# Transformer layer with two feed-forward blocks, gated convolution and latent attention

A Trainium2 kernel in raw Bass, and a series of changes to it. Each change is traced through the code, then its result is given.

The sync engine streams weight units into the two slots of `RAW`; ACT writes a high part to `WHI`, DVE writes the remainder to `WLO`, and PE multiplies both with activations that are split the same way. PE accumulates in PSUM banks, ACT and DVE combine the halves, and GpSimd takes squares, low parts and part of the convolution. For attention, PE broadcasts the inverse key norms through `EXPAND`, DVE scales `KN` in place and writes the scaled `KROT` to `KRH`, and a loop of four trips handles two heads per trip with scores, softmax, transposed probabilities and values. Buffers are reused heavily: `QS`, `VS`, `KRH` and `EXPAND` all lie inside `U`. Counting semaphores such as `wlo_ready`, `k_scaled`, `q_static` and `o_done` order the handovers, with thresholds that are constants or are computed from the unit number or the loop index.

## The inputs

The reference program's inputs, by name, type and shape:

~~~text
x: float32 [1, 256, 2048]
positions: int32 [1, 256]
ffn1_norm: float32 [1, 2048]
ffn1_w_gate: float32 [1, 2048, 5504]
ffn1_w_up: float32 [1, 2048, 5504]
ffn1_w_down: float32 [1, 5504, 2048]
mix_norm: float32 [1, 2048]
w_in: float32 [1, 2048, 2880]
q_norm: float32 [1, 512]
w_uq: float32 [1, 512, 1536]
kv_norm: float32 [1, 256]
w_ukv: float32 [1, 256, 2048]
q_head_norm: float32 [1, 192]
k_head_norm: float32 [1, 192]
dw_kernel: float32 [1, 31, 1024]
dw_bias: float32 [1, 1024]
conv_norm: float32 [1, 1024]
w_out: float32 [1, 2048, 2048]
ffn2_norm: float32 [1, 2048]
ffn2_w_gate: float32 [1, 2048, 5504]
ffn2_w_up: float32 [1, 2048, 5504]
ffn2_w_down: float32 [1, 5504, 2048]
final_norm: float32 [1, 2048]
~~~

## The kernel

This version passes the check below. Parts that the changes do not touch are left out, as marked.

~~~python
import concourse.bass as bass
import concourse.mybir as mybir
import numpy as np
from concourse.alu_op_type import AluOpType as ALU
from contextlib import ExitStack
F32, F32R, I32 = mybir.dt.float32, mybir.dt.float32r, mybir.dt.int32
ACT = mybir.ActivationFunctionType
AX = mybir.AxisListType
ds = bass.ds
P = 128
TOK = 256
TB = TOK // P
DM = 2048
DT = DM // P
FF = 5504
CONV = 1024
CT = CONV // P
TAPS = 31
PAD = TAPS // 2
HEADS, NOPE, ROPE, VD = 8, 128, 64, 128
QK = NOPE + ROPE
QR, KVR = 512, 256
EPS = 1e-6
SCALE = QK ** -0.5
KC = 4
UNIT = 2048
PARTS = [(0, 16), (16, 16), (32, 11)]
TWO_PI = 2 * np.pi
MAGIC = 1.5 * 2.0 ** 23
def pi_chunks():
    left, out = TWO_PI, []
    for grid in (2.0 ** -9, 2.0 ** -21, 2.0 ** -33, 2.0 ** -45):
        c = np.floor(left / grid) * grid
        out.append(float(c))
        left -= c
    return out
GAIN_ROWS = [("ffn1_norm", 16), ("mix_norm", 16), ("ffn2_norm", 16), ("final_norm", 16), ("conv_norm", 8),
# ... lines 38 to 42 left out
G_QN, G_KN, G_QR, G_KR = _r, _r + 1, _r + 2, _r + 3
GAINS = _r + 4
FULL_PAIRS = [n // 2 for _, n in PARTS]
PAIR_COUNT = [(n + 1) // 2 for _, n in PARTS]
DOWN_UNITS = [(n + KC - 1) // KC for _, n in PARTS]
PART_UNITS = [KC * PAIR_COUNT[i] + 4 * DOWN_UNITS[i] for i in range(3)]
PART_GROUPS = [PAIR_COUNT[i] + 4 for i in range(3)]
FFN_UNITS, FFN_GROUPS, FFN_PAIRS = sum(PART_UNITS), sum(PART_GROUPS), sum(PAIR_COUNT)
MIX_UNITS, MIX_GROUPS = 48, 17
GLU_PAIRS = CT // 2
def build_layer(nc, io):
    stack = ExitStack()
    with stack:
        def sb(name, shape, dt=F32):
            return stack.enter_context(nc.sbuf_tensor(name, shape, dt))
        def sem(name):
            return stack.enter_context(nc.semaphore(name))
        X = sb("X", [P, DT, TOK])
        XN = sb("XN", [P, DT, 2 * TOK], F32R)
        H = sb("H", [P, 18, 2 * TOK], F32R)
        RAW = sb("RAW", [P, 2, UNIT])
        WHI = sb("WHI", [P, 2, UNIT], F32R)
        WLO = sb("WLO", [P, 2, UNIT], F32R)
        TOKS = sb("TOKS", [P, TB, DM])
        LOSUM = sb("LOSUM", [P, 4, TOK])
        SUM = sb("SUM", [P, 4, TOK])
        GATE = sb("GATE", [P, 2, TOK])
        HID = sb("HID", [P, 2, TOK])
        RINV = sb("RINV", [P, TOK])
        RINV2 = sb("RINV2", [P, TOK])
        ROOT = sb("ROOT", [P, TOK])
        SQ = sb("SQ", [P, 2, TOK])
        SQT = sb("SQT", [P, 2, TOK])
        U = sb("U", [P, CT, TOK + 2 * PAD])
        Y = sb("Y", [P, CT, TOK])
        KN = sb("KN", [P, HEADS, TOK])
        V = sb("V", [P, TB, HEADS * VD])
        KROT = sb("KROT", [P, TOK])
        KPSQ = sb("KPSQ", [ROPE, TOK])
        COS = sb("COS", [P, TOK])
        SIN = sb("SIN", [P, TOK])
        TAPW = sb("TAPW", [P, CT * TAPS])
        GAIN = sb("GAIN", [P, GAINS])
        IDENT = sb("IDENT", [P, P])
        ONES = sb("ONES", [P, P])
        SEL = sb("SEL", [P, HEADS, HEADS])
        EPST = sb("EPST", [P, 1])
        FREQ = sb("FREQ", [P, 4])
        QKG = sb("QKG", [P, 1])
        QSTAT = sb("QSTAT", [P, 4, 2 * HEADS])
        QRMS = sb("QRMS", [P, 2, 2 * HEADS])
        SMALL = sb("SMALL", [P, 2, 4, TB])
        YSTAT = sb("YSTAT", [P, 2, TB])
        PS = stack.enter_context(nc.psum_tensor("PS", [P, 8, 512], F32))
        QN = TOKS[:, 0, :].rearrange("p (t n) -> p t n", t=8)
        QROT = TOKS[:, 1, 0:1024].rearrange("p (t n) -> p t n", t=4)
        SQB = TOKS[:, 1, 1024:2048].rearrange("p (t n) -> p t n", t=4)
        U_flat = U[:, :, :].rearrange("p t n -> p (t n)")
        KRH = U_flat[:, 0:1024].rearrange("p (t n) -> p t n", t=4)
        QS = U_flat[:, 1024:1536].rearrange("p (e n) -> p e n", e=2)
        VS = U_flat[:, 1536:2048].rearrange("p (e k n) -> p e k n", e=2, k=2)
        EXPAND = U_flat[0:HEADS, 1024:2048]
        QRS = [RINV, KROT]
        PB = LOSUM[:, :, :].rearrange("p (e b) n -> p e b n", e=2)
        PN = SUM[:, :, :].rearrange("p (e b) n -> p e b n", e=2)
        PT = [GATE, HID]
        YG = KN[:, 0:4, :]
        KG, KSW = GATE[:, 0, :], GATE[:, 1, :]
        KRINV = GATE[0:HEADS, 1, :]
        GROWS = SUM[0:GAINS, 0, 0:P]
        TAPR = V[0:TAPS, 0, :]
        HALVES = FREQ[:, 2:4]
        TAB = Y
        sem_raw = [sem("raw_loaded_0"), sem("raw_loaded_1")]
        names = """whi_ready wlo_ready units_used banks_free losum_ready scaled gate_ready hid_ready
# ... lines 118 to 120 left out
            u_ready conv_dve conv_pool kv_scaled kv_normed kv_hi kv_lo kpe_gained kpe_moved kpe_mixed krot_ready kpe_sq
            zq_scaled zq_normed zq_hi zq_lo hsq_ready hstat_done kroot_ready krinv_ready kbcast_done
            k_scaled qstat_copied qstat_sum qroot_ready qrinv_ready qscale_ready qkg_ready qrot_gained qrot_moved
            qrot_mixed qrot_ready q_static v_static qr_static qr_zeroed scores_done max_ready bias_ready exp_ready den_ready
            probs_ready probs_turned probsT_ready o_done o_hi_ready o_lo_ready y_scaled y_silu a_hi_ready
            a_lo_ready y_gained y_turned y_copied y_scaled_out stored""".split()
        S = {n: sem(n) for n in names}
        (whi_ready, wlo_ready, units_used, banks_free, losum_ready, scaled, gate_ready, hid_ready,
# ... lines 129 to 132 left out
         kpe_mixed, krot_ready, kpe_sq, zq_scaled, zq_normed, zq_hi, zq_lo, hsq_ready, hstat_done,
         kroot_ready, krinv_ready, kbcast_done, k_scaled, qstat_copied, qstat_sum, qroot_ready, qrinv_ready,
         qscale_ready, qkg_ready, qrot_gained, qrot_moved, qrot_mixed, qrot_ready, q_static, v_static, qr_static, qr_zeroed,
         scores_done, max_ready, bias_ready, exp_ready, den_ready, probs_ready, probs_turned, probsT_ready, o_done,
         o_hi_ready, o_lo_ready, y_scaled, y_silu, a_hi_ready, a_lo_ready, y_gained, y_turned, y_copied, y_scaled_out,
         stored) = (S[n] for n in names)
        MIX_N, MIX_G, MIX_X = FFN_UNITS, FFN_GROUPS, 4 + 12
        FFN_N, FFN_G, FFN_X = [0, MIX_N + MIX_UNITS], [0, MIX_G + MIX_GROUPS], [4, MIX_X + 4]
        WO_N, WO_G = MIX_N + 32, MIX_G + 13
        KV_G, ZQ_G, V_G, K_G, Q_G, R_G = (MIX_G + i for i in (4, 5, 6, 7, 9, 11))
        ST_FFN1, ST_MIX, ST_KV, ST_ZQ, ST_CONV, ST_FFN2, ST_OUT = range(7)
        SQ_STEPS = [8, 8, 1, 2, 4, 8, 8]
        SQ_END = [sum(SQ_STEPS[:i + 1]) for i in range(7)]
        STAT_BANK = [4 - 4 * (g % 2) for g in FFN_G]
        ROPE_STEPS = 41
        def part_start(f, p):
            return (FFN_N[f] + sum(PART_UNITS[:p]), FFN_G[f] + sum(PART_GROUPS[:p]),
                    f * FFN_PAIRS + sum(PAIR_COUNT[:p]), FFN_X[f] + 4 * p)
        def over(r, n):
            return r.unsqueeze(1).broadcast_to([r.shape[0], n, TOK])
        def f32(a):
            return a.bitcast(F32)
        def gain(name, t):
            return GAIN[:, GAIN_AT[name] + t:GAIN_AT[name] + t + 1]
        def loads_by(n, c, uq_units):
            return n * 16 + (32 - 16 * (c % 2) + 32 * uq_units)
        CONV_DVE, CONV_POOL = [0, 2, 4, 5, 6], [1, 3, 7]
        DVE_STEPS, POOL_STEPS = TAPS + 1, 2 * TAPS - 1
        CONV_DVE_END, CONV_POOL_END = DVE_STEPS * len(CONV_DVE), POOL_STEPS * len(CONV_POOL)
        def window_of(t, k):
            return U[:, t, k:k + TOK], TAPW[:, t * TAPS + k:t * TAPS + k + 1]
        block = stack.enter_context(nc.Block())
        @block.sync
        def _(sp):
            slot_free_at = sp.alloc_register("slot_free_at")
            def load(n, c, pieces):
                if not (isinstance(n, int) and n < 2):
                    free_at = n - 1
                    if not isinstance(n, int):
                        sp.reg_mov(slot_free_at, free_at)
                        free_at = slot_free_at
                        sp.wait_ge(wlo_ready, 1)
                    sp.wait_ge(wlo_ready, free_at)
                for dst, src in pieces:
                    sp.dma_start(dst, src).then_inc(sem_raw[c % 2], 16)
            def slot(c, kc, w):
                return RAW[:, c % 2, 0:kc * w].rearrange("p (k w) -> p k w", w=w)
            def load_two(n, c, k0, wa, ca, wb, cb, w):
                v = slot(c, KC, 2 * w)
                load(n, c, [(v[:, :, 0:w], wa[:, k0:k0 + KC, ds(ca, w)]),
                            (v[:, :, w:2 * w], wb[:, k0:k0 + KC, ds(cb, w)])])
            def load_one(n, c, k0, kc, wa, ca, w):
                v, h = slot(c, kc, w), kc // 2
                load(n, c, [(v[:, 0:h, :], wa[:, k0:k0 + h, ds(ca, w)]),
                            (v[:, h:kc, :], wa[:, k0 + h:k0 + kc, ds(ca, w)])])
            def rows(w):
                return w[0].rearrange("(k p) n -> p k n", p=P)
            def ffn(f):
                wg, wu, wd = (rows(io[f"ffn{f + 1}_w_{s}"]) for s in ("gate", "up", "down"))
                for p, (t0, nt) in enumerate(PARTS):
                    n, du = part_start(f, p)[0], DOWN_UNITS[p]
                    def pair(q, at, w=2 * P):
                        for c in range(KC):
                            col = q * (2 * P) + t0 * P
                            load_two(at + c, c, KC * c, wg, col, wu, col, w)
                    pair(0, n)
                    pair(1, n + KC)
                    with sp.Fori(1, FULL_PAIRS[p] // 2) as i:
                        for e in range(2):
                            pair(i * 2 + e, i * (2 * KC) + (n + e * KC))
                    for q in range(FULL_PAIRS[p] // 2 * 2, PAIR_COUNT[p]):
                        pair(q, n + KC * q, P * min(2, nt - 2 * q))
                    n += KC * PAIR_COUNT[p]
                    with sp.Fori(0, 2) as i:
                        for e in range(2):
                            for u in range(du):
# ... lines 209 to 218 left out
            for c in range(KC):
                load_one(MIX_N + 16 + c, c, KC * c, KC, w_in, 2 * CONV + QR, KVR + ROPE)
            for c in range(KC):
                load_one(MIX_N + 20 + c, c, KC * c, KC, w_in, 2 * CONV, QR)
            for n, s in ((24, 1), (26, 0)):
                for c in range(2):
                    v = RAW[:, c, 0:1024].rearrange("p (k h d) -> p k h d", k=2, d=P)
                    load(MIX_N + n + c, c, [(v[:, k], w_kv[:, k, s, 4 * c:4 * c + 4]) for k in range(2)])
            for n, d0, d in ((28, 0, NOPE), (30, NOPE, ROPE)):
                for c in range(2):
                    v = RAW[:, c, 0:KC * 4 * d].rearrange("p (k h d) -> p k h d", k=KC, d=d)
                    load(MIX_N + n + c, c, [(v[:, k], w_q[:, k, 4 * c:4 * c + 4, d0:d0 + d]) for k in range(KC)])
            with sp.Fori(0, 2) as i:
                for e in range(2):
                    for u, k0 in enumerate((8, 12, 0, 4)):
# ... lines 234 to 236 left out
            for b in range(TB):
                sp.wait_ge(y_scaled_out, b + 1)
                sp.dma_start(y_dram[:, b, :], TOKS[:, b, :]).then_inc(stored, 16)
            sp.wait_ge(stored, 16 * TB)
        @block.gpsimd
        def _(pool):
            done = {"term": 0, "added": 0}
            def square(a, first):
                if first:
                    pool.tensor_tensor(SQ[:], a, a, ALU.mult).then_inc(sq_added, 1)
                else:
                    pool.wait_ge(sq_added, done["added"])
                    pool.tensor_tensor(SQT[:], a, a, ALU.mult).then_inc(sq_term, 1)
                    done["term"] += 1
                    pool.wait_ge(sq_term, done["term"])
                    pool.tensor_tensor(SQ[:], SQ[:], SQT[:], ALU.add).then_inc(sq_added, 1)
                done["added"] += 1
# ... lines 254 to 265 left out
            def step(ins):
                ins.then_inc(rope_step, 1)
                steps[0] += 1
                pool.wait_ge(rope_step, steps[0])
# ... lines 270 to 274 left out
            def turns(k, scale):
                step(pool.tensor_scalar(K[k], A, 1.0 / (TWO_PI * scale), MAGIC, ALU.mult, ALU.add))
                step(pool.tensor_scalar(K[k], K[k], MAGIC, None, ALU.subtract))
            def take(k, c, scale):
                step(pool.tensor_scalar(TAB[:, 6, :], K[k], chunk[c] * scale, None, ALU.mult))
                step(pool.tensor_tensor(A, A, TAB[:, 6, :], ALU.subtract))
# ... lines 281 to 304 left out
            def hidden_lo(q, tile, w=2):
                pool.wait_ge(h_hi_ready, q + 1)
                pool.tensor_tensor(H[:, ds(tile, w), TOK:], HID[:, 0:w, :], f32(H[:, ds(tile, w), 0:TOK]),
                                   ALU.subtract).then_inc(h_lo_ready, 1)
# ... lines 309 to 357 left out
            square(SUM[:, 0:2, :], True)
            pool.tensor_tensor(KPSQ[:], SUM[0:ROPE, 2, :], SUM[0:ROPE, 2, :], ALU.mult).then_inc(kpe_sq, 1)
            conv(1, 3)
            pool.wait_ge(zq_scaled, 1)
# ... lines 362 to 377 left out
        def _(act):
            uq_units = [0]
            def split(n, c, w=UNIT):
                act.wait_ge(sem_raw[c % 2], loads_by(n, c, uq_units[0]))
                if not (isinstance(n, int) and n < 2):
                    act.wait_ge(units_used, n - 1)
                act.activation(WHI[:, c % 2, 0:w], RAW[:, c % 2, 0:w], ACT.Copy).then_inc(whi_ready, 1)
            def losum(g, s, used, nt=4):
                act.wait_ge(units_used, used)
                if not (isinstance(g, int) and g < 1):
                    act.wait_ge(banks_free, g)
                act.activation(LOSUM[:, 0:nt, :], PS[:, 4 * s:4 * s + nt, TOK:], ACT.Copy).then_inc(losum_ready, 1)
            def silu(q, w=2):
                act.wait_ge(scaled, q + 1)
                act.activation(GATE[:, 0:w, :], SUM[:, 0:w, :], ACT.Silu).then_inc(gate_ready, 1)
            def hidden_hi(q, tile, w=2):
                act.wait_ge(hid_ready, q + 1)
                act.activation(H[:, ds(tile, w), 0:TOK], HID[:, 0:w, :], ACT.Copy).then_inc(h_hi_ready, 1)
            def residual_hi(m, update, name, idx):
                act.wait_ge(x_updated, update + 1)
                for t in range(4 * m, 4 * m + 4):
                    act.activation(XN[:, t, 0:TOK], X[:, t, :], ACT.Copy, scale=gain(name, t)).then_inc(x_hi_ready, 1)
            def root(st, src, dst, scale, also=None):
                act.wait_ge(stat_done, st + 1)
                if st:
                    act.wait_ge(rinv_ready, st)
                act.activation(dst, src, ACT.Sqrt, scale=scale, bias=EPST[:, 0:1]).then_inc(root_ready, 1)
            def no():
                pass
# ... lines 407 to 432 left out
            def taps_and_root():
                act.wait_ge(taps_turned, 1)
                act.activation(TAPW[:], PS[:, 6, 0:CT * TAPS], ACT.Copy).then_inc(taps_ready, 1)
                root(ST_FFN1, PS[:, 4, 0:TOK], ROOT[:], 1.0 / DM)
            def sines():
                act.wait_ge(rope_step, ROPE_STEPS)
                act.activation(SIN[:], TAB[:, 1, :], ACT.Sin).then_inc(sin_ready, 1)
                act.activation(TAB[:, 5, :], TAB[:, 1, :], ACT.Sin, scale=0.5).then_inc(sin_ready, 1)
            def window(n, jobs, w=UNIT, count=KC, skip=0):
                for c in range(skip, count):
                    split(n + c, c, w)
                    if 0 < c <= len(jobs):
                        jobs[c - 1]()
            def ffn(f, before, extra):
                for p, (_, nt) in enumerate(PARTS):
                    n, g, q0, x0 = part_start(f, p)
                    du = DOWN_UNITS[p]
                    def pair_jobs(q, g, s, used, tile, w=2):
                        return [lambda: losum(g, s, used, 2 * w), lambda: silu(q, w), lambda: hidden_hi(q, tile, w)]
# ... lines 452 to 454 left out
                    else:
                        window(n, before + [extra if p == 0 else no])
                    s0 = g % 2
                    window(n + KC, pair_jobs(q0, g, s0, n + KC, 0))
# ... lines 459 to 493 left out
            def final_copy(m, s):
                act.wait_ge(y_turned, m + 1)
                act.activation(TOKS[:, :, 4 * m * P:4 * (m + 1) * P], PS[:, 4 * s:4 * s + TB, :], ACT.Copy).then_inc(y_copied, 1)
            jobs = ffn(0, [], taps_and_root)
            def glu_jobs(j):
                def sigmoid():
                    act.wait_ge(glu_scaled, j + 1)
                    act.activation(GATE[:], SUM[:, 2:4, :], ACT.Sigmoid).then_inc(sig_ready, 1)
                return [lambda: losum(MIX_G + j, j % 2, MIX_N + KC * (j + 1)), sigmoid]
            window(MIX_N, [jobs[0], jobs[1], lambda: root(ST_MIX, PS[:, 4, 0:TOK], ROOT[:], 1.0 / DM)])
            for j in range(1, GLU_PAIRS):
                window(MIX_N + KC * j, glu_jobs(j - 1))
            window(MIX_N + 16, glu_jobs(GLU_PAIRS - 1), KC * (KVR + ROPE))
            def kv_losum():
                act.wait_ge(units_used, MIX_N + 20)
                act.wait_ge(banks_free, KV_G)
                act.activation(LOSUM[:, 0:2, :], PS[:, 0:2, TOK:], ACT.Copy).then_inc(losum_ready, 1)
                act.activation(LOSUM[0:ROPE, 2, :], PS[0:ROPE, 2, TOK:], ACT.Copy).then_inc(losum_ready, 1)
            def kpe_moves():
                act.wait_ge(kpe_gained, 1)
                h = ROPE // 2
                for dst, d0, s0, n in ((KG, ROPE, 0, ROPE), (KSW, 0, h, h), (KSW, h, 0, h),
                                       (KSW, ROPE, h, h), (KSW, ROPE + h, 0, h)):
                    act.activation(dst[d0:d0 + n, :], KG[s0:s0 + n, :], ACT.Copy).then_inc(kpe_moved, 1)
            def latent_hi(count, ready, n, dst, name):
                act.wait_ge(ready, 1)
                for t in range(n):
                    act.activation(dst[:, t, 0:TOK], SUM[:, t, :], ACT.Copy, scale=gain(name, t)).then_inc(count, 1)
# ... lines 522 to 555 left out
            for i, src in enumerate((KN[:, 0:4], KN[:, 4:8], QN[:, 0:4], QN[:, 4:8], QROT)):
                act.wait_ge(banks_free, K_G + (i + 1 if i < 4 else 6))
                if i >= 2:
                    act.wait_ge(hstat_done, i - 1)
                act.activation((SQB, SUM[:])[i % 2], src, ACT.Square).then_inc(hsq_ready, 1)
                if i == 3:
                    act.wait_ge(hstat_done, 2)
                    act.activation(ROOT[0:HEADS, :], PS[0:HEADS, 6, 0:TOK], ACT.Sqrt, scale=1.0 / QK,
                                   bias=EPST[0:HEADS, 0:1]).then_inc(kroot_ready, 1)
            act.wait_ge(banks_free, R_G + 2)
            act.activation(LOSUM[:], QROT, ACT.Copy, scale=GAIN[:, G_QR:G_QR + 1]).then_inc(qrot_gained, 1)
            act.wait_ge(qrot_gained, 1)
            act.wait_ge(hstat_done, 4)
            h = ROPE // 2
            for d in range(4):
                src = d ^ 1
                act.activation(SUM[d * h:(d + 1) * h], LOSUM[src * h:(src + 1) * h], ACT.Copy).then_inc(qrot_moved, 1)
            act.wait_ge(hstat_done, 5)
            act.activation(QSTAT[:, 0, :], PS[:, 7, 16:32], ACT.Copy).then_inc(qstat_copied, 1)
            act.wait_ge(qstat_sum, 1)
            act.activation(QSTAT[:, 2, :], QSTAT[:, 1, :], ACT.Sqrt, scale=1.0 / QK,
                           bias=EPST[:, 0:1]).then_inc(qroot_ready, 1)
            root(ST_CONV, PS[:, 5, 0:TOK], ROOT[:], 1.0 / CONV)
            act.wait_ge(conv_dve, CONV_DVE_END)
            act.wait_ge(conv_pool, CONV_POOL_END)
            act.dma_start(EXPAND, io["expand"]).then_inc(expand_loaded, 16)
            act.wait_ge(kbcast_done, 4)
            act.wait_ge(qkg_ready, 1)
            act.wait_ge(k_scaled, HEADS)
            with act.Fori(0, HEADS // 2) as i:
                for e in range(2):
                    act.wait_ge(o_done, i * 2)
                    act.activation(QS[:, e, :], QN[:, ds(i * 2 + e, 1), :], ACT.Copy,
                                   scale=QKG[:, 0:1]).then_inc(q_static, 1)
                for e in range(2):
                    r = slice(e * ROPE, (e + 1) * ROPE)
                    act.activation(QRS[e][r, :].unsqueeze(1), QROT[r, ds(i, 1), :], ACT.Copy).then_inc(qr_static, 1)
                for e in range(2):
                    act.wait_ge(bias_ready, i * 2 + (e + 1))
                    for b in range(TB):
                        act.activation(PB[:, e, b, :], PS[:, e, b * TOK:(b + 1) * TOK], ACT.Exp,
                                       bias=SMALL[:, e, 1, b:b + 1], scale=QRMS[:, 1, ds(i * 2 + (e + 8 * b), 1)],
                                       accum_out=SMALL[:, e, 2, b:b + 1]).then_inc(exp_ready, 1)
                for e in range(2):
                    act.wait_ge(probs_turned, i * 2 + (e + 1))
                    act.activation(PT[e][:], PS[:, 2 + e, :], ACT.Copy).then_inc(probsT_ready, 1)
                for e in range(2):
                    act.wait_ge(o_done, i * 2 + (e + 1))
                    act.activation(H[:, ds(i * 2 + (8 + e), 1), 0:TOK], PS[:, 4 + e, 0:TOK],
                                   ACT.Copy).then_inc(o_hi_ready, 1)
            act.wait_ge(y_scaled, 1)
            for t in range(CT):
                act.activation(Y[:, t, :], Y[:, t, :], ACT.Silu, scale=gain("conv_norm", t)).then_inc(y_silu, 1)
            act.wait_ge(y_silu, CT)
            act.activation(H[:, 0:CT, 0:TOK], Y[:], ACT.Copy).then_inc(a_hi_ready, 1)
            jobs = []
            for m in range(4):
                window(WO_N + KC * m, jobs, skip=2 if m == 0 else 0)
                jobs = [lambda m=m: losum(WO_G + m, (WO_G + m) % 2, WO_N + KC * (m + 1)),
                        lambda m=m: residual_hi(m, MIX_X + m, "ffn2_norm", 8 + m)]
            jobs = ffn(1, jobs, lambda: root(ST_FFN2, PS[:, STAT_BANK[1], 0:TOK], ROOT[:], 1.0 / DM))
            for job in jobs:
                job()
# ... lines 619 to 622 left out
        def _(dve):
            def split(n, c, w=UNIT):
                dve.wait_ge(whi_ready, n + 1)
                dve.tensor_tensor(WLO[:, c % 2, 0:w], RAW[:, c % 2, 0:w], f32(WHI[:, c % 2, 0:w]),
                                  ALU.subtract).then_inc(wlo_ready, 1)
            def window(n, jobs, w=UNIT, skip=0):
                for c in range(skip, KC):
                    split(n + c, c, w)
                    if 0 < c <= len(jobs):
                        jobs[c - 1]()
            def no():
                pass
            def add_halves(g, s, nt, dst, count=None):
                dve.wait_ge(losum_ready, g + 1 if count is None else count)
                dve.tensor_tensor(dst, PS[:, 4 * s:4 * s + nt, 0:TOK], LOSUM[:, 0:nt, :], ALU.add).then_inc(banks_free, 1)
            def pair_sums(q, g, s, stat, w=2):
                add_halves(g, s, 2 * w, SUM[:, 0:2 * w, :])
                dve.wait_ge(banks_free, g + 1)
                dve.wait_ge(rinv_ready, stat + 1)
                dve.tensor_tensor(SUM[:, 0:2 * w, :], SUM[:, 0:2 * w, :], over(RINV[:], 2 * w), ALU.mult).then_inc(scaled, 1)
            def hidden(q, w=2):
                dve.wait_ge(gate_ready, q + 1)
                if not (isinstance(q, int) and q < 1):
                    dve.wait_ge(h_lo_ready, q)
                dve.tensor_tensor(HID[:, 0:w, :], GATE[:, 0:w, :], SUM[:, w:2 * w, :], ALU.mult).then_inc(hid_ready, 1)
            def residual_add(g, m, scale):
                add_halves(g, g % 2, 4, SUM[:])
                dve.wait_ge(banks_free, g + 1)
                xs = X[:, 4 * m:4 * m + 4, :]
                dve.scalar_tensor_tensor(out=xs, in0=SUM[:], scalar=scale, in1=xs,
                                         op0=ALU.mult, op1=ALU.add).then_inc(x_updated, 1)
# ... lines 654 to 660 left out
            def inverse(st, dst):
                dve.wait_ge(root_ready, st + 1)
                dve.reciprocal(dst, ROOT[:]).then_inc(rinv_ready, 1)
            def ffn(f, before, stat):
                for p, (_, nt) in enumerate(PARTS):
                    n, g, q0, x0 = part_start(f, p)
                    du, s0 = DOWN_UNITS[p], g % 2
                    def pair_jobs(q, g, s, w=2):
                        return [lambda: pair_sums(q, g, s, stat, w), lambda: hidden(q, w)]
                    if f == p == 0:
                        window(n, [], skip=2)
                        inverse(stat, RINV[:])
                    else:
                        window(n, before + [lambda: inverse(stat, RINV[:]) if p == 0 else no()])
                    window(n + KC, pair_jobs(q0, g, s0))
                    with dve.Fori(1, FULL_PAIRS[p] // 2) as i:
# ... lines 677 to 706 left out
            def conv(j, c):
# ... lines 708 to 712 left out
                for k in range(8 * c, 8 * c + 8):
                    acc = acc2 if k % 2 else Y[:, t, :]
                    if k == TAPS:
                        dve.wait_ge(conv_dve, start + k)
# ... lines 717 to 720 left out
                    elif k == 1:
# ... lines 722 to 724 left out
                        ins = dve.tensor_scalar(acc, u, tap, None, ALU.mult)
                    else:
                        u, tap = window_of(t, k)
                        dve.wait_ge(conv_dve, start + k - 1)
                        ins = dve.scalar_tensor_tensor(out=acc, in0=u, scalar=tap, in1=acc, op0=ALU.mult, op1=ALU.add)
                    ins.then_inc(conv_dve, 1)
            def glu_sums(j):
                if j:
                    dve.wait_ge(u_ready, j)
                add_halves(MIX_G + j, j % 2, 4, SUM[:])
            def scale_by(dst, r, count):
                dve.tensor_tensor(dst, dst, r, ALU.mult).then_inc(count, 1)
            window(MIX_N, jobs + [lambda: inverse(ST_MIX, RINV[:])])
            for j in range(1, GLU_PAIRS + 1):
                for c in range(KC):
                    split(MIX_N + KC * j + c, c, UNIT if j < GLU_PAIRS else KC * (KVR + ROPE))
                    if c == 1:
                        glu_sums(j - 1)
# ... lines 743 to 749 left out
            dve.tensor_tensor(SUM[:, 0:2, :], PS[:, 0:2, 0:TOK], LOSUM[:, 0:2, :], ALU.add)
            dve.tensor_tensor(SUM[0:ROPE, 2, :], PS[0:ROPE, 2, 0:TOK], LOSUM[0:ROPE, 2, :], ALU.add).then_inc(banks_free, 1)
            dve.wait_ge(banks_free, KV_G + 1)
            dve.tensor_tensor(SUM[:, 0:2, :], SUM[:, 0:2, :], over(RINV[:], 2), ALU.mult)
            scale_by(SUM[0:ROPE, 2, :], RINV[0:ROPE, :], kv_scaled)
            dve.wait_ge(kv_scaled, 1)
            dve.tensor_scalar(KG[0:ROPE, :], SUM[0:ROPE, 2, :], GAIN[0:ROPE, G_KR:G_KR + 1], None,
                              ALU.mult).then_inc(kpe_gained, 1)
            conv(3, 1)
# ... lines 759 to 768 left out
            def latent_lo(count, hi, normed, n, dst, name):
                dve.wait_ge(normed, 1)
                for t in range(n):
                    dve.wait_ge(hi, t + 1)
                    dve.scalar_tensor_tensor(out=dst[:, t, TOK:], in0=SUM[:, t, :], scalar=gain(name, t),
                                             in1=f32(dst[:, t, 0:TOK]), op0=ALU.mult, op1=ALU.subtract).then_inc(count, 1)
# ... lines 775 to 808 left out
            dve.wait_ge(krot_ready, 1)
            dve.reciprocal(KRINV, ROOT[0:HEADS, :]).then_inc(krinv_ready, 1)
            dve.wait_ge(qrot_moved, 4)
            dve.tensor_tensor(QROT, LOSUM[:], over(COS[:], 4), ALU.mult).then_inc(qrot_mixed, 1)
            scale_by(SUM[:], over(SIN[:], 4), qrot_mixed)
            dve.wait_ge(qrot_mixed, 2)
            dve.tensor_tensor(QROT, QROT, SUM[:], ALU.add).then_inc(qrot_ready, 1)
            dve.wait_ge(qstat_copied, 1)
            dve.tensor_tensor(QSTAT[:, 1, :], PS[:, 7, 0:16], QSTAT[:, 0, :], ALU.add).then_inc(qstat_sum, 1)
            dve.wait_ge(qroot_ready, 1)
            dve.reciprocal(QRMS[:, 0, :], QSTAT[:, 2, :]).then_inc(qrinv_ready, 1)
            dve.wait_ge(qrinv_ready, 1)
            dve.tensor_scalar(QRMS[:, 1, :], QRMS[:, 0, :], SCALE, None, ALU.mult).then_inc(qscale_ready, 1)
            dve.tensor_scalar(QSTAT[:, 3, :], QRMS[:, 0, :], -SCALE, None, ALU.mult).then_inc(qscale_ready, 1)
            inverse(ST_CONV, RINV2[:])
            dve.wait_ge(conv_pool, CONV_POOL_END)
            dve.wait_ge(conv_dve, CONV_DVE_END)
            for j in range(HEADS // 2):
                dve.wait_ge(kbcast_done, j + 1)
                dve.tensor_tensor(KN[:, 2 * j:2 * j + 2, :], KN[:, 2 * j:2 * j + 2, :],
                                  PS[:, j, :].rearrange("p (e n) -> p e n", e=2), ALU.mult)
                for e in range(2):
                    r = slice(e * ROPE, (e + 1) * ROPE)
                    dve.tensor_tensor(KRH[r, j, :], KROT[r, :], PS[r, j, e * TOK:(e + 1) * TOK],
                                      ALU.mult).then_inc(k_scaled, 1)
            dve.wait_ge(k_scaled, HEADS)
            dve.memset(QRS[0][ROPE:, :], 0.0).then_inc(qr_zeroed, 1)
            dve.memset(QRS[1][0:ROPE, :], 0.0).then_inc(qr_zeroed, 1)
            dve.wait_ge(kbcast_done, 4)
            dve.wait_ge(banks_free, V_G + 1)
            with dve.Fori(0, HEADS // 2) as i:
                for e in range(2):
                    dve.wait_ge(o_done, i * 2)
                    dve.tensor_copy(VS[:, e, :, :], V[:, :, ds(i * (2 * VD) + e * VD, VD)]).then_inc(v_static, 1)
                for e in range(2):
                    dve.wait_ge(scores_done, i * 2 + (e + 1))
                    dve.reduce_max(SMALL[:, e, 0, :], PS[:, e, :].rearrange("p (b n) -> p b n", b=TB),
                                   AX.X).then_inc(max_ready, 1)
                    dve.wait_ge(max_ready, i * 2 + (e + 1))
                    dve.tensor_tensor(SMALL[:, e, 1, :].unsqueeze(2), SMALL[:, e, 0, :].unsqueeze(2),
                                      QSTAT[:, 3, :].rearrange("p (b h) -> p b h", b=TB)[:, :, ds(i * 2 + e, 1)],
                                      ALU.mult).then_inc(bias_ready, 1)
                for e in range(2):
                    dve.wait_ge(exp_ready, i * 4 + (2 * e + 2))
                    dve.reciprocal(SMALL[:, e, 3, :], SMALL[:, e, 2, :]).then_inc(den_ready, 1)
                    dve.wait_ge(den_ready, i * 2 + (e + 1))
                    for b in range(TB):
                        dve.tensor_scalar(PN[:, e, b, :], PB[:, e, b, :], SMALL[:, e, 3, b:b + 1], None,
                                          ALU.mult).then_inc(probs_ready, 1)
                for e in range(2):
                    dve.wait_ge(o_hi_ready, i * 2 + (e + 1))
                    dve.tensor_tensor(H[:, ds(i * 2 + (8 + e), 1), TOK:], PS[:, 4 + e, 0:TOK].unsqueeze(1),
                                      f32(H[:, ds(i * 2 + (8 + e), 1), 0:TOK]), ALU.subtract).then_inc(o_lo_ready, 1)
            dve.wait_ge(a_hi_ready, 1)
            dve.tensor_tensor(H[:, 0:CT, TOK:], Y[:], f32(H[:, 0:CT, 0:TOK]), ALU.subtract).then_inc(a_lo_ready, 1)
            jobs = []
            for m in range(4):
                window(WO_N + KC * m, jobs, skip=2 if m == 0 else 0)
                jobs = [lambda m=m: residual_add(WO_G + m, m, 1.0),
                        lambda m=m: residual_lo(m, "ffn2_norm", 8 + m)]
# ... lines 869 to 878 left out
        def _(pe):
            mm = pe.matmul
            def unit(n, c, banks, width, ks, rhs, k_first, k_last, widths=None):
                pe.wait_ge(wlo_ready, n + 1)
                s = c % 2
                for j, k in enumerate(ks):
                    for t, bank in enumerate(banks):
                        w = P if widths is None else widths[t]
                        at = j * width + t * P
                        first, last = k == k_first, k == k_last
                        def hi():
                            return mm(PS[0:w, bank, :], WHI[:, s, at:at + w], rhs(k), start=first, stop=last)
                        def lo():
                            return mm(PS[0:w, bank, 0:TOK], WLO[:, s, at:at + w], rhs(k)[:, 0:TOK],
                                      start=False, stop=False)
                        if last:
                            lo()
                            ins = hi()
                        else:
                            hi()
                            ins = lo()
                ins.then_inc(units_used, 1)
            def xn(k):
                return XN[:, k, :]
            def hid(k):
                return H[:, k, :]
            def free(g):
                if not (isinstance(g, int) and g < 2):
                    pe.wait_ge(banks_free, g - 1)
            def bank_set(s, n=4):
                return list(range(4 * s, 4 * s + n))
            def stat(st, bank):
                pe.wait_ge(sq_added, SQ_END[st])
                mm(PS[:, bank, 0:TOK], ONES[:], SQ[:, 0, :], start=True, stop=False)
                mm(PS[:, bank, 0:TOK], ONES[:], SQ[:, 1, :], start=False, stop=True).then_inc(stat_done, 1)
# ... lines 914 to 921 left out
            def ffn(f, hook, residual):
                for p, (_, nt) in enumerate(PARTS):
                    n, g, q0, _ = part_start(f, p)
                    s0 = g % 2
                    pair(n, g, s0, hook=hook if p == 0 else None, residual=residual if p == 0 else None)
                    if p == 0:
                        pe.wait_ge(root_ready, (ST_FFN1, ST_FFN2)[f] + 1)
# ... lines 929 to 945 left out
                    if (f, p) == (1, 2):
                        for m in range(4):
                            if m >= 2:
                                pe.wait_ge(y_copied, m - 1)
                            down(n + du * m, g + m, (g + m) % 2, du * m,
                                 (lambda: turn_result(m - 1, g + m - 1)) if m else None)
                        return g + 3
                    with pe.Fori(0, 2) as i:
# ... lines 954 to 963 left out
            def turn_x(m):
                for t in range(4):
                    for b in range(TB):
                        ins = pe.transpose(PS[:, 2 * m + t // 2, (t % 2) * TOK + b * P:(t % 2) * TOK + (b + 1) * P],
                                           TOKS[:, b, (4 * m + t) * P:(4 * m + t + 1) * P], IDENT[:])
                ins.then_inc(x_turned, 1)
# ... lines 970 to 988 left out
            def mix_stat():
                pe.wait_ge(banks_free, MIX_G)
                stat(ST_MIX, 4)
# ... lines 992 to 996 left out
            for c in range(KC):
                unit(MIX_N + 16 + c, c, [0, 1, 2], KVR + ROPE, range(KC * c, KC * c + KC), xn, 0, DT - 1, [P, P, ROPE])
            free(ZQ_G)
            for c in range(KC):
# ... lines 1001 to 1031 left out
            for i in range(2):
                pe.wait_ge(hsq_ready, i + 1)
                for t in range(4):
                    ins = mm(PS[0:HEADS, 6, 0:TOK], SEL[:, 4 * i + t, :], (SQB, SUM[:])[i][:, t, :], start=(i + t == 0), stop=False)
                if i:
                    ins = mm(PS[0:HEADS, 6, 0:TOK], ONES[0:ROPE, 0:HEADS], KPSQ[:], start=False, stop=True)
                ins.then_inc(hstat_done, 1)
            for i in range(2, 5):
                pe.wait_ge(hsq_ready, i + 1)
                for t in range(4):
                    for b in range(TB):
                        lhs = (SQB, SUM[:])[i % 2][:, t, b * P:(b + 1) * P]
                        if i < 4:
                            at, rhs = 4 * (i - 2) + t + 8 * b, ONES[:, 0:1]
                        else:
                            at, rhs = 16 + 2 * t + 8 * b, HALVES
                        ins = mm(PS[:, 7, at:at + rhs.shape[1]], lhs, rhs, start=True, stop=True)
                ins.then_inc(hstat_done, 1)
            stat(ST_CONV, 5)
            pe.wait_ge(expand_loaded, 16)
            pe.wait_ge(krinv_ready, 1)
            pe.wait_ge(banks_free, R_G + 2)
            for j in range(HEADS // 2):
                for e in range(2):
                    h = 2 * j + e
                    ins = mm(PS[:, j, e * TOK:(e + 1) * TOK], EXPAND[:, h * P:(h + 1) * P], KRINV, start=True, stop=True)
                ins.then_inc(kbcast_done, 1)
            pe.wait_ge(k_scaled, HEADS)
            pe.wait_ge(qrot_ready, 1)
            pe.wait_ge(qr_zeroed, 2)
            pe.wait_ge(root_ready, ST_CONV + 1)
            with pe.Fori(0, HEADS // 2) as i:
                for e in range(2):
                    pe.wait_ge(q_static, i * 2 + (e + 1))
                    pe.wait_ge(qr_static, i * 2 + (e + 1))
                    for b in range(TB):
                        out = PS[:, e, b * TOK:(b + 1) * TOK]
                        mm(out, QS[:, e, b * P:(b + 1) * P],
                           KN[:, ds(i * 2 + e, 1), :], start=True, stop=False)
                        ins = mm(out, QRS[e][:, b * P:(b + 1) * P], KRH[:, ds(i, 1), :], start=False, stop=True)
                    ins.then_inc(scores_done, 1)
                for e in range(2):
                    pe.wait_ge(probs_ready, i * 4 + (2 * e + 2))
                    for b in range(TB):
                        for k in range(TB):
                            ins = pe.transpose(PS[:, 2 + e, k * TOK + b * P:k * TOK + (b + 1) * P],
                                               PN[:, e, b, k * P:(k + 1) * P], IDENT[:])
                    ins.then_inc(probs_turned, 1)
                for e in range(2):
                    pe.wait_ge(probsT_ready, i * 2 + (e + 1))
                    pe.wait_ge(v_static, i * 2 + (e + 1))
                    pe.wait_ge(o_lo_ready, i * 2)
                    for k in range(TB):
                        ins = mm(PS[:, 4 + e, 0:TOK], VS[:, e, k, :], PT[e][:, k, :], start=(k == 0), stop=(k == 1))
                    ins.then_inc(o_done, 1)
            for m in range(4):
                g = WO_G + m
                if m == 0:
                    pe.wait_ge(o_lo_ready, HEADS)
                free(g)
                for u, k0 in enumerate((8, 12, 0, 4)):
                    if u == 2:
                        pe.wait_ge(a_lo_ready, 1)
                    unit(WO_N + KC * m + u, u, bank_set(g % 2), 4 * P, range(k0, k0 + KC), hid, 8, 7)
            def ffn2_stat():
                pe.wait_ge(banks_free, FFN_G[1])
                stat(ST_FFN2, STAT_BANK[1])
            g = ffn(1, ffn2_stat, 32)
            turn_result(3, g)
            pe.wait_ge(sq_added, SQ_END[ST_OUT])
            for b in range(TB):
                for t in range(2):
                    ins = mm(PS[:, 3, b:b + 1], SQ[:, t, b * P:(b + 1) * P], ONES[:, 0:1], start=(t == 0), stop=(t == 1))
            ins.then_inc(stat_done, 1)
def kernel(**inputs):
# ... lines 1107 to 1109 left out
    lane = np.arange(P)
    freq = (10000.0 ** (-(np.arange(ROPE // 2, dtype=np.float32) * 2.0 / ROPE))).astype(np.float32)
    consts = {
        "ident": np.eye(P, dtype=np.float32),
        "sel": np.ascontiguousarray(np.broadcast_to(np.eye(HEADS, dtype=np.float32), (P, HEADS, HEADS))),
        "expand": np.repeat(np.eye(HEADS, dtype=np.float32), P, axis=1),
        "freq": np.stack([freq[lane % 32], np.where(lane % 64 < 32, -1.0, 1.0), lane < ROPE, lane >= ROPE], 1).astype(np.float32),
    }
    arrays, io = {}, {}
    for name, a in {**inputs, **consts}.items():
        a = np.ascontiguousarray(a)
        arrays[f"in_{name}"] = a
        io[name] = nc.dram_tensor(f"in_{name}", a.shape, mybir.dt.from_np(a.dtype), kind="ExternalInput").ap()
    io["y"] = nc.dram_tensor("out_y", (1, TOK, DM), F32, kind="ExternalOutput").ap()
# ... lines 1124 to 1126 left out
~~~

## The check

Each version is built for the chip and then run in the instruction-level simulator with its race detector on. The run must end, and the outputs must be finite and agree with the reference within bounds. A version can fail by a data race (a PSUM bank conflict among them), a semaphore race, a deadlock, NaN or inf, wrong values, a read of memory that it has not written, or a refusal by the build. The simulator fills memory that was never written with NaN and refuses most reads of bytes that still belong to an earlier tile.

## Change 1, to the kernel above

~~~diff
--- before.py
+++ after.py
@@ -579,12 +579,11 @@
             act.wait_ge(conv_dve, CONV_DVE_END)
             act.wait_ge(conv_pool, CONV_POOL_END)
             act.dma_start(EXPAND, io["expand"]).then_inc(expand_loaded, 16)
-            act.wait_ge(kbcast_done, 4)
             act.wait_ge(qkg_ready, 1)
             act.wait_ge(k_scaled, HEADS)
             with act.Fori(0, HEADS // 2) as i:
                 for e in range(2):
-                    act.wait_ge(o_done, i * 2)
+                    act.wait_ge(o_done, i * 2 + 1)
                     act.activation(QS[:, e, :], QN[:, ds(i * 2 + e, 1), :], ACT.Copy,
                                    scale=QKG[:, 0:1]).then_inc(q_static, 1)
                 for e in range(2):
@@ -600,7 +599,7 @@
                     act.wait_ge(probs_turned, i * 2 + (e + 1))
                     act.activation(PT[e][:], PS[:, 2 + e, :], ACT.Copy).then_inc(probsT_ready, 1)
                 for e in range(2):
-                    act.wait_ge(o_done, i * 2 + (e + 1))
+                    act.wait_ge(o_done, i * 2 + (e + 2))
                     act.activation(H[:, ds(i * 2 + (8 + e), 1), 0:TOK], PS[:, 4 + e, 0:TOK],
                                    ACT.Copy).then_inc(o_hi_ready, 1)
             act.wait_ge(y_scaled, 1)
@@ -824,7 +823,10 @@
             dve.wait_ge(conv_pool, CONV_POOL_END)
             dve.wait_ge(conv_dve, CONV_DVE_END)
             for j in range(HEADS // 2):
-                dve.wait_ge(kbcast_done, j + 1)
+                if j < HEADS // 2 - 1:
+                    dve.wait_ge(kbcast_done, j + 1)
+                else:
+                    dve.wait_ge(o_done, 1)
                 dve.tensor_tensor(KN[:, 2 * j:2 * j + 2, :], KN[:, 2 * j:2 * j + 2, :],
                                   PS[:, j, :].rearrange("p (e n) -> p e n", e=2), ALU.mult)
                 for e in range(2):
@@ -833,12 +835,11 @@
                                       ALU.mult).then_inc(k_scaled, 1)
             dve.wait_ge(k_scaled, HEADS)
             dve.memset(QRS[0][ROPE:, :], 0.0).then_inc(qr_zeroed, 1)
-            dve.memset(QRS[1][0:ROPE, :], 0.0).then_inc(qr_zeroed, 1)
-            dve.wait_ge(kbcast_done, 4)
+            dve.memset(QRS[1][0:ROPE, :], 0.0).then_inc(o_lo_ready, 1)
             dve.wait_ge(banks_free, V_G + 1)
             with dve.Fori(0, HEADS // 2) as i:
                 for e in range(2):
-                    dve.wait_ge(o_done, i * 2)
+                    dve.wait_ge(o_done, i * 2 + 1)
                     dve.tensor_copy(VS[:, e, :, :], V[:, :, ds(i * (2 * VD) + e * VD, VD)]).then_inc(v_static, 1)
                 for e in range(2):
                     dve.wait_ge(scores_done, i * 2 + (e + 1))
@@ -1055,10 +1056,11 @@
                 for e in range(2):
                     h = 2 * j + e
                     ins = mm(PS[:, j, e * TOK:(e + 1) * TOK], EXPAND[:, h * P:(h + 1) * P], KRINV, start=True, stop=True)
-                ins.then_inc(kbcast_done, 1)
+                ins.then_inc(kbcast_done if j < HEADS // 2 - 1 else o_done, 1)
             pe.wait_ge(k_scaled, HEADS)
             pe.wait_ge(qrot_ready, 1)
-            pe.wait_ge(qr_zeroed, 2)
+            pe.wait_ge(qr_zeroed, 1)
+            pe.wait_ge(o_lo_ready, 1)
             pe.wait_ge(root_ready, ST_CONV + 1)
             with pe.Fori(0, HEADS // 2) as i:
                 for e in range(2):
@@ -1080,14 +1082,14 @@
                 for e in range(2):
                     pe.wait_ge(probsT_ready, i * 2 + (e + 1))
                     pe.wait_ge(v_static, i * 2 + (e + 1))
-                    pe.wait_ge(o_lo_ready, i * 2)
+                    pe.wait_ge(o_lo_ready, i * 2 + 1)
                     for k in range(TB):
                         ins = mm(PS[:, 4 + e, 0:TOK], VS[:, e, k, :], PT[e][:, k, :], start=(k == 0), stop=(k == 1))
                     ins.then_inc(o_done, 1)
             for m in range(4):
                 g = WO_G + m
                 if m == 0:
-                    pe.wait_ge(o_lo_ready, HEADS)
+                    pe.wait_ge(o_lo_ready, HEADS + 1)
                 free(g)
                 for u, k0 in enumerate((8, 12, 0, 4)):
                     if u == 2:
~~~

The last broadcast increment moves from `kbcast_done` to `o_done` and the second zeroing increment from `qr_zeroed` to `o_lo_ready`, with most later thresholds raised by one and two `kbcast_done` waits removed. Two things are to be checked: whether every wait on `o_done` and `o_lo_ready` counts the added increment, and whether ACT's writes of `QS` follow the matmuls that read `EXPAND` in the same bytes.

`o_done` receives one increment from the broadcast at `j` = 3 and two in each of four head trips, nine in all. DVE asks for 1 before the last pair of `KN`; the `QS` and `VS` copies ask for 1, 3, 5 and 7; the `H` copy asks for 2 to 9. `o_lo_ready` gets one from the `QRS[1]` memset and eight from the subtractions; PE asks for 1, then 1, 3, 5, 7, then `HEADS + 1` = 9. `kbcast_done` gets 3 against waits of 1 to 3. PE issues the broadcasts before it waits for `k_scaled`, and DVE runs the memset before its head loop, so each threshold counts the extra increment and no circle closes.

`EXPAND` is rows 0 to 7 of `U_flat` columns 1024 to 2047; `QS` is columns 1024 to 1535. Head 7's matmul is the last of eight that read `EXPAND`, and the Trainium skill, "TensorE: Matmul & The Clock Gate", states that matmuls complete in program order. ACT's first `QS` copy waits for `o_done` at 1, which that matmul gives. DVE's first `VS` copy, into columns 1536 to 1791, waits for the same count. All reads of `EXPAND` therefore precede both writes.

Verdict: it passes the check.

Result: the version passed the check.

## Change 2, on top of change 1

~~~diff
--- before.py
+++ after.py
@@ -583,7 +583,7 @@
             act.wait_ge(k_scaled, HEADS)
             with act.Fori(0, HEADS // 2) as i:
                 for e in range(2):
-                    act.wait_ge(o_done, i * 2 + 1)
+                    act.wait_ge(o_done, i * 2)
                     act.activation(QS[:, e, :], QN[:, ds(i * 2 + e, 1), :], ACT.Copy,
                                    scale=QKG[:, 0:1]).then_inc(q_static, 1)
                 for e in range(2):
~~~

The `o_done` threshold that ACT awaits before copying into `QS` at the top of each head iteration goes from `i * 2 + 1` to `i * 2`. Two things are to be checked: whether the first iteration's `QS` writes are still ordered after the matmuls that read `EXPAND`, and whether each later iteration's writes are still ordered after the score matmuls that read the previous `QS`.

At `i` = 0 the new threshold is 0, so this wait holds nothing back. Before the loop ACT still runs `act.wait_ge(k_scaled, HEADS)`, which is 8. DVE gives two increments for each of four pairs, and the pair at `j` = 3 is multiplied only after `dve.wait_ge(o_done, 1)`. That increment belongs to the broadcast matmul of head 7. The Trainium skill, "TensorE: Matmul & The Clock Gate", states that matmuls complete in program order, so the other seven have read `EXPAND` too. The path from PE through `o_done`, DVE and `k_scaled` to ACT orders the first `QS` writes.

In trip `i` of 1 to 3 the threshold `i * 2` counts the broadcast and all but one of the `i * 2` increments that the value matmuls of the earlier trips give. ACT has by then issued the previous trip's second `H` copy, whose wait is `i * 2 + (e + 2)` with the earlier index: 3, 5 and 7 before trips 1, 2 and 3. Those counts include both increments from the value matmuls of that trip, which follow its score matmuls on PE. The previous `QS` has been read before ACT overwrites it.

Verdict: it passes the check.

Result: the version passed the check.

## Change 3, to the kernel above

~~~diff
--- before.py
+++ after.py
@@ -584,7 +584,7 @@
             act.wait_ge(k_scaled, HEADS)
             with act.Fori(0, HEADS // 2) as i:
                 for e in range(2):
-                    act.wait_ge(o_done, i * 2)
+                    act.wait_ge(o_done, i * 2 + 1)
                     act.activation(QS[:, e, :], QN[:, ds(i * 2 + e, 1), :], ACT.Copy,
                                    scale=QKG[:, 0:1]).then_inc(q_static, 1)
                 for e in range(2):
~~~

The `o_done` threshold that ACT awaits before copying into `QS` at the top of each head iteration goes from `i * 2` to `i * 2 + 1`. Two things are to be checked: whether `o_done` can reach 1 without the `q_static` increments of the first iteration, and whether in later iterations the previous `QS` contents have been read by the score matmuls before they are overwritten.

In this kernel the four broadcasts raise `kbcast_done`, and `o_done` is raised by `ins.then_inc(o_done, 1)` after the value matmuls in PE's head loop. At `i` = 0 ACT now waits for 1 before it writes `QS`. PE reaches the first value matmul only after the score matmuls of the same trip, and those stand behind `pe.wait_ge(q_static, i * 2 + (e + 1))`, which asks for 1. The first `q_static` increment is on the `QS` copy that ACT has not issued. ACT needs `o_done` at 1 from PE, PE needs `q_static` at 1 from ACT, and both counts are 0. DVE copies `VS` and then waits for `scores_done` at 1, behind PE.

For later trips, the value matmuls of all earlier trips give exactly `i * 2` increments, and they follow the score matmuls that read the earlier `QS`. A threshold of `i * 2` already covers those reads, while 3 at `i` = 1 asks for a matmul of the same trip. The circle closes in the first trip, so the kernel deadlocks there.

Verdict: it deadlocks.

Result: the version deadlocked.

~~~text
DeadlockException: Deadlock detected!
simulate(): machine quiescent with 6 timeline(s) still parked — deadlock:
  Core 0: PE waits for ACT, ACT waits for PE.
  The program has branches, so an instruction said to be still to come may never run.
  Core 0: PE is stuck at I-9614 (EventSemaphore, just before kernel.py:1069): q_static (Sem172) is 0 and must be >= 1. ACT I-3381 (Activation, kernel.py:588) would add 1, but comes 2 instructions after I-13392, where ACT is stuck; 1 more instruction would add to it.
  Core 0: ACT is stuck at I-13392 (FusedRegOps, just before kernel.py:588): o_done (Sem184) is 0 and must be >= 1. PE I-9665 (Matmult, kernel.py:1085) would add 1, but comes 26 instructions after I-9614, where PE is stuck; 1 more instruction would add to it.
[cut]
~~~

## Change 4, on top of change 1

~~~diff
--- before.py
+++ after.py
@@ -1056,11 +1056,10 @@
                 for e in range(2):
                     h = 2 * j + e
                     ins = mm(PS[:, j, e * TOK:(e + 1) * TOK], EXPAND[:, h * P:(h + 1) * P], KRINV, start=True, stop=True)
-                ins.then_inc(kbcast_done if j < HEADS // 2 - 1 else o_done, 1)
+                ins.then_inc(kbcast_done, 1)
             pe.wait_ge(k_scaled, HEADS)
             pe.wait_ge(qrot_ready, 1)
-            pe.wait_ge(qr_zeroed, 1)
-            pe.wait_ge(o_lo_ready, 1)
+            pe.wait_ge(qr_zeroed, 2)
             pe.wait_ge(root_ready, ST_CONV + 1)
             with pe.Fori(0, HEADS // 2) as i:
                 for e in range(2):
@@ -1082,7 +1081,7 @@
                 for e in range(2):
                     pe.wait_ge(probsT_ready, i * 2 + (e + 1))
                     pe.wait_ge(v_static, i * 2 + (e + 1))
-                    pe.wait_ge(o_lo_ready, i * 2 + 1)
+                    pe.wait_ge(o_lo_ready, i * 2)
                     for k in range(TB):
                         ins = mm(PS[:, 4 + e, 0:TOK], VS[:, e, k, :], PT[e][:, k, :], start=(k == 0), stop=(k == 1))
                     ins.then_inc(o_done, 1)
~~~

On PE, the last broadcast increments `kbcast_done` again, the wait before the head loop asks for `qr_zeroed` at 2, and the in-loop `o_lo_ready` threshold drops by one. Two things are to be checked: whether DVE's wait for `o_done` at 1 is met before it scales the last pair of `KN`, and whether `qr_zeroed` receives the two increments PE waits for.

DVE still has the branch in which `j` = 3 runs `dve.wait_ge(o_done, 1)` before scaling the last pair of `KN`. On PE all four broadcasts now raise `kbcast_done`, so `o_done` is first raised by a value matmul inside the head loop. PE stands before that loop at `pe.wait_ge(k_scaled, HEADS)`, which asks for 8. DVE passes `j` = 0, 1 and 2 with `kbcast_done` at 1, 2 and 3 and gives two `k_scaled` increments each, 6 in all. The remaining two follow the `o_done` wait. PE waits for DVE's last pair, and DVE waits for a matmul that PE issues after this wait. ACT is held at its own `k_scaled` wait of 8 as well.

`qr_zeroed` gets one increment, from the memset of `QRS[0][ROPE:, :]`; the memset of `QRS[1]` raises `o_lo_ready`. PE's wait for 2 is a second fault. It stands after the `k_scaled` wait in PE's order, and both memsets come after the last pair on DVE, so the first circle is met before it. The kernel deadlocks.

Verdict: it deadlocks.

Result: the version deadlocked.

~~~text
DeadlockException: Deadlock detected!
simulate(): machine quiescent with 10 timeline(s) still parked — deadlock:
  Core 0: PE waits for DVE, DVE waits for PE.
  The program has branches, so an instruction said to be still to come may never run.
  Core 0: PE is stuck at I-9602 (EventSemaphore, just after kernel.py:1058): k_scaled (Sem161) is 6 and must be >= 8. DVE I-5214 (TensorTensor, kernel.py:834) would add 1, but comes 1 instruction after I-5213, where DVE is stuck; 1 more instruction would add to it.
  Core 0: DVE is stuck at I-5213 (TensorTensor, kernel.py:830): o_done (Sem184) is 0 and must be >= 1. PE I-9665 (Matmult, kernel.py:1086) would add 1, but comes 31 instructions after I-9602, where PE is stuck; 1 more instruction would add to it.
[cut]
~~~
